# A change to a kernel

A Trainium2 kernel in Tile. Each change is traced through the code before it is run; then its result is given, and at the end why.

## The inputs

From the reference program:

~~~python
D_MODEL = 1024
BATCH = 1
SEQ = 512
DEPTH = 2
CHUNK = 64
HEAD_DIM = 64
QBLOCK = 128
ROPE_THETA = 10000.0
EPS = 1e-6
NEG = -1e30
A_HEADS = 8
IDX_HEADS = 4
IDX_DIM = 64
IDX_TOPK_MAX = 256
B_HEADS = 8
B_PAST_CHUNKS = 8
B_REL_CLIP = 256
C_HEADS = 8
D_HEADS = 8
D_KV_HEADS = 2
D_GROUP = D_HEADS // D_KV_HEADS
D_WINDOW = 128
D_WINDOW_CHUNKS = -(-D_WINDOW // CHUNK)
D_FF = 2816
CONV_WIDTH = 3
N_EVEN = (DEPTH + 1) // 2
N_ODD = DEPTH // 2
EVEN_SPLITS = (A_HEADS * HEAD_DIM, A_HEADS * HEAD_DIM, A_HEADS * HEAD_DIM,
               IDX_HEADS * IDX_DIM, IDX_DIM, IDX_HEADS,
               B_HEADS * HEAD_DIM, B_HEADS * HEAD_DIM, B_HEADS * HEAD_DIM)
ODD_SPLITS = (C_HEADS * HEAD_DIM, C_HEADS * HEAD_DIM, C_HEADS * HEAD_DIM, C_HEADS,
              D_HEADS * HEAD_DIM, D_KV_HEADS * HEAD_DIM, D_KV_HEADS * HEAD_DIM)
EVEN_IN = sum(EVEN_SPLITS)
ODD_IN = sum(ODD_SPLITS)
EVEN_OUT = (A_HEADS + B_HEADS) * HEAD_DIM
_drawn_inputs = setup_inputs
def setup_inputs(seed: int = 0) -> dict:
    key = jax.random.key(seed)
    ks = jax.random.split(key, 17)
    f32 = jnp.float32
    nrm = lambda k, shape, s: jax.random.normal(k, shape, f32) * s
    return {
        'x': nrm(ks[0], (BATCH, SEQ, D_MODEL), 1.0),
        'norm_mix_g': 1.0 + nrm(ks[1], (DEPTH, D_MODEL), 0.1),
        'norm_ffn_g': 1.0 + nrm(ks[2], (DEPTH, D_MODEL), 0.1),
        'norm_out_g': 1.0 + nrm(ks[3], (D_MODEL,), 0.1),
        'even_w_in': nrm(ks[4], (N_EVEN, D_MODEL, EVEN_IN), D_MODEL ** -0.5),
        'even_w_out': nrm(ks[5], (N_EVEN, EVEN_OUT, D_MODEL), EVEN_OUT ** -0.5),
        'idx_k_ln_g': 1.0 + nrm(ks[6], (N_EVEN, IDX_DIM), 0.1),
        'idx_k_ln_b': nrm(ks[7], (N_EVEN, IDX_DIM), 0.02),
        'rel_bias': nrm(ks[8], (N_EVEN, B_HEADS, 2 * B_REL_CLIP + 1), 0.5),
        'odd_w_in': nrm(ks[9], (N_ODD, D_MODEL, ODD_IN), D_MODEL ** -0.5),
        'odd_w_out': nrm(ks[10], (N_ODD, ODD_OUT, D_MODEL), ODD_OUT ** -0.5),
        'forget_b': jax.random.uniform(ks[11], (N_ODD, C_HEADS), f32, 1.0, 5.0),
        'sinks': nrm(ks[12], (N_ODD, D_HEADS), 1.0),
        'ffn_w_up': nrm(ks[13], (DEPTH, D_MODEL, 2 * D_FF), D_MODEL ** -0.5),
        'ffn_conv_w': nrm(ks[14], (DEPTH, CONV_WIDTH, 2 * D_FF), CONV_WIDTH ** -0.5),
        'ffn_conv_b': nrm(ks[15], (DEPTH, 2 * D_FF), 0.02),
        'ffn_w_down': nrm(ks[16], (DEPTH, D_FF, D_MODEL), D_FF ** -0.5),
    }
def setup_inputs(seed=0):
    import zlib
    import numpy as np
    out = dict(_drawn_inputs(seed))
    spreads = {}
    factors = {'idx_k_ln_b': 4.264, 'sinks': 8.0}
    for name, (base, spread) in spreads.items():
        noise = np.random.default_rng([zlib.crc32(name.encode()), seed]).standard_normal(out[name].shape)
        drawn = base * np.exp(spread * noise) if base else spread * noise
        out[name] = jnp.asarray(drawn.astype(out[name].dtype))
    for name, factor in factors.items():
        out[name] = (out[name] * factor).astype(out[name].dtype)
    return out
~~~

## The kernel

This version passes the check below. Parts that the changes do not touch are left out, as marked.

~~~python
from contextlib import ExitStack
import numpy as np
import concourse.bass as bass
import concourse.tile as tile
from concourse import mybir
from concourse.masks import make_identity
from concourse._compat import with_exitstack
F32 = mybir.dt.float32
F32R = mybir.dt.float32r
AF = mybir.ActivationFunctionType
OP = mybir.AluOpType
PSUM = bass.MemoryType.PSUM
D = 1024
SEQ = 512
NT = SEQ // 128
KD = D // 128
HD = 64
# ... lines 18 to 20 left out
BIG = 1e30
# ... lines 22 to 32 left out
    for nm in ("A1", "vA", "A2"):
# ... lines 34 to 53 left out
def ffn_plan(layer):
    plan = []
    for j in range(NFF):
        plan.append(("g", layer, j))
        plan.append(("u", layer, j))
    for g in range(NFF):
        plan.append(("w", layer, g))
    return plan
PLAN = stream_plan()
WIDE = [k for k in PLAN if k[0] not in ("i", "d")]
# ... lines 64 to 74 stand in the diff
    nc = tc.nc
    cp = ctx.enter_context(tc.tile_pool(name="const", bufs=1))
    hp = ctx.enter_context(tc.tile_pool(name="resid", bufs=1))
    xp = ctx.enter_context(tc.tile_pool(name="xt", bufs=1))
    wp = ctx.enter_context(tc.tile_pool(name="wts", bufs=4))
# ... lines 80 to 91 stand in the diff
    ident = cp.tile([128, 128], F32, name="ident")
    make_identity(nc, ident)
    ropeC = cp.tile([128, NT, 2, HD], F32, name="ropeC")
    ropeS = cp.tile([128, NT, 2, HD], F32, name="ropeS")
    ones = cp.tile([128, 128], F32, name="ones")
    R = cp.tile([128, SEQ], F32, name="R")
    lfh = cp.tile([128, 2, NT, 8], F32R, name="lfh")
    class Stream:
        def __init__(self):
            self.pos = 0
            self.ready = {}
# ... lines 103 to 129 left out
    class Later:
        def __init__(self):
            self.q = []
# ... lines 133 to 141 left out
        def drain(self):
            while self.q:
                self.q.pop(0)[1]()
    later = Later()
    def mm3(o, lh, ll, rh, rl, start, stop):
        nc.tensor.matmul(o, lh, rh, start=start, stop=False)
        nc.tensor.matmul(o, lh, rl, start=False, stop=False)
        nc.tensor.matmul(o, ll, rh, start=False, stop=stop)
    xT = [xp.tile([128, KD, SEQ], F32R, name=f"xT{i}") for i in range(2)]
# ... lines 151 to 154 left out
        nc.scalar.activation(dh, src, AF.Copy, scale=rs[:, t:t + 1])
# ... lines 156 to 158 left out
    def inv_root(dst, v):
        nc.scalar.activation(dst, v, AF.Sqrt, bias=epsc)
        nc.vector.reciprocal(dst, dst)
    nc.vector.memset(ones, 1.0)
    wt = bank("tp")
    for i in range(9):
        nc.tensor.matmul(wt[:, :128], ones, ones, start=i == 0, stop=i == 8)
    hold_ss = {}
    rs = cp.tile([128, NT], F32, name="rs")
# ... lines 168 to 185 stand in the diff
                eng = nc.vector if p == KD // 2 - 1 else nc.gpsimd
                eng.tensor_tensor(a2, a2, sq, OP.add)
        ss = hold_ss["t"] = sp.tile([128, SEQ], F32, name="scr2", tag="scr2", bufs=2)
# ... lines 189 to 196 stand in the diff
    def token_roots():
        pt = bank("tp", (128, NT))
        for t in range(NT):
            nc.tensor.matmul(pt[:, t:t + 1], hold_ss["t"][:, t * 128:(t + 1) * 128], ones[:, 0:1],
                             start=True, stop=True)
        inv_root(rs, pt)
    def roots(t0=0, t1=NT, copy=True):
        n = t1 - t0
        dg = sp.tile([128, NT, 128], F32, name="os", tag="os", bufs=1)
# ... lines 206 to 216 left out
    class Fill:
        def __init__(self):
            self.q = []
        def add(self, gens):
            self.q += list(gens)
            return self
        def step(self, n):
            while n > 0 and self.q:
                try:
                    next(self.q[0])
                    n -= 1
                except StopIteration:
                    self.q.pop(0)
        def run(self):
            while self.q:
                self.step(1)
    def run(gen):
        for _ in gen:
            pass
    def tok_group(name, ncol, evac):
        hold = {}
        def piece(t):
            if t == 0:
                hold["w"] = [W.get((name, g), ncol) for g in range(4)]
            ws = hold["w"]
            o = bank("acc")
            for k in range(KD):
                wh, wl = ws[k // 2]
                mm3(o[:, :ncol], xT[0][:, k, t * 128:(t + 1) * 128], xT[1][:, k, t * 128:(t + 1) * 128],
                    wh[:, k % 2, :], wl[:, k % 2, :], k == 0, k == KD - 1)
                if t == NT - 1:
                    W.ahead(min(2, k // 2))
                yield
            later.tick()
            evac(t, o[:, :ncol])
        return [piece(t) for t in range(NT)]
# ... lines 253 to 262 left out
    def chan_mm(o, ws, c0=0, c1=SEQ):
# ... lines 264 to 269 left out
    def rope(src, t, which, dst, nh):
# ... lines 271 to 279 left out
        else:
            n2 = nh // 2
            c = c[:, :, None, :].to_broadcast([128, 2, n2, HD])
            s = s[:, :, None, :].to_broadcast([128, 2, n2, HD])
# ... lines 284 to 287 left out
                    (v2[:, :, :, 32:64], sv[:, :, :, 0:32], s[:, :, :, 32:64])]
        for d, x, y in trip:
            nc.vector.tensor_tensor(d, x, y, OP.mult)
# ... lines 291 to 297 stand in the diff
            if (c // 2) not in hold:
                hold[c // 2] = W.get((name, c // 2), 128)
            return [x[:, 4 * (c % 2):4 * (c % 2) + 4] for x in hold[c // 2]]
        def mm(c, o, ks, c0=0, c1=SEQ):
            wh, wl = weights(c)
            for k in ks:
                y = ys(k)
                mm3(o[:, c0:c1], wh[:, k, :], wl[:, k, :], y[:, 0, c0:c1], y[:, 1, c0:c1], k == 0, k == 3)
# ... lines 306 to 311 left out
        def first():
# ... lines 313 to 322 left out
        def piece(c):
            if c % 2 == 0:
                W.ahead(2)
            o = bank("acc")
            yield from mm(c, o, range(4))
            done(c, o)
        return ([first()] if lead else []) + [piece(c) for c in range(KD) if c not in lead]
# ... lines 330 to 391 stand in the diff
            if e == 1:
# ... lines 393 to 422 stand in the diff
        return f
    def chan_pair(mp, qkey, kkey, store):
        def evac(dh, dl, o, f):
            v = sp.tile([128, SEQ], F32, name="os", tag="os", bufs=1)
            nc.vector.scalar_tensor_tensor(v, o, f, R, op0=OP.mult, op1=OP.mult)
            nc.scalar.activation(dh, v, AF.Copy)
            nc.gpsimd.tensor_tensor(dl, v, dh.bitcast(F32), OP.subtract)
        def q():
            qk = mp.tile([128, 2, 2, SEQ], F32R, name="qk", tag="qk", bufs=3)
# ... lines 432 to 437 left out
        def k():
            qk = store["qk"]
# ... lines 440 to 454 left out
    with ExitStack() as st:
        mp = st.enter_context(tc.tile_pool(name="mix0", bufs=1))
        cmask = mp.tile([128, 128], F32, name="cmask")
# ... lines 458 to 462 left out
        iq = mp.tile([128, 2, 2, SEQ], F32R, name="qk", tag="qk", bufs=3)
        ik = mp.tile([128, 2, 2, SEQ], F32R, name="qk", tag="qk", bufs=3)
# ... lines 465 to 481 left out
            def turn():
                pt = bank("tp", (128, 4, 128))
                for b in range(3):
                    nc.tensor.transpose(pt[:, b, :], qr[:, 2 * b:2 * b + 2].rearrange("p a d -> p (a d)"), ident)
                ts_ = slice(t * 128, (t + 1) * 128)
                hilo(iq[:, 0, :, ts_], iq[:, 1, :, ts_], pt[:, 0:2])
                hilo(ik[:, 0, 0, ts_], ik[:, 1, 0, ts_], pt[:, 2])
# ... lines 489 to 498 left out
        work = {}
        def idx_scores(i):
# ... lines 501 to 503 left out
            tmp = mp.tile([128, 2, 512], F32, name="P", tag="P", bufs=2)
            for hp in range(2):
                ss_ = [bank("s")[:, :w] for _ in range(2)]
                for pas, (x, y) in enumerate(((0, 0), (0, 1), (1, 0))):
                    for e in range(2):
                        r = slice(64 * e, 64 * e + 64)
                        nc.tensor.matmul(ss_[e], iq[r, x, hp, i * 128:w], ik[r, y, 0, 0:w],
                                         start=pas == 0, stop=pas == 2)
                for e in range(2):
                    hh = 2 * hp + e
                    rl = tmp[:, e, :w]
                    nc.scalar.activation(rl, ss_[e], AF.Relu)
                    if hh == 0:
                        nc.vector.tensor_scalar(wk, rl, wi[:, i, 0:1], 0.0, op0=OP.mult, op1=OP.add)
# ... lines 518 to 524 stand in the diff
            vb += 1
            if vb >= 2 and vb < 5:
                if vb == 2:
                    later.drain()
                idx_scores(vb - 1)
        def topk(i):
            wk = work[i]
            for r in range(TOPK // 8):
                m8 = smp.tile([128, 8], F32, name="m8", tag="m8")
                nc.vector.max(m8, wk)
                nc.vector.match_replace(wk, m8, wk, -3e38)
            nc.vector.tensor_scalar(wk, wk, -2e38, BIG, op0=OP.is_gt, op1=OP.mult)
            nc.gpsimd.memset(wk[0:64, 128 * i + 64:128 * i + 128], BIG)
        def bias_b(hh):
            def f():
                T = mp.tile([128, 512], F32, name="T", tag="T", bufs=2)
                nc.sync.dma_start(T, a["relb"][hh])
                nc.gpsimd.tensor_scalar(T, T, -1.0, 1.0, op0=OP.mult, op1=OP.mult)
                nc.gpsimd.memset(T[0:64, 448:512], BIG)
                return [T[:, 384 - 128 * i:512] for i in range(NT)]
            return f
        pairs = [{} for _ in range(8)]
        VA = {}
        qkA = {}
        def evac_vA(t, o):
            if t == 0:
                VA["t"] = mp.tile([128, NT, 8, 2, HD], F32R, name="VS", tag="VS", bufs=1)
            evac_v(VA["t"], 8)(t, o)
        def evac_A(half):
            def f(t, o):
                if t == 0:
                    for p in range(2):
                        qkA[2 * half + p] = mp.tile([128, 2, 2, SEQ], F32R, name="qk", tag="qk", bufs=3)
                qr = sp.tile([128, 8, HD], F32, name="scr2", tag="scr2", bufs=2)
                rope(o.rearrange("p (a d) -> p a d", a=8), t, slice(0, 2), qr, 8)
                def turn():
                    pt = bank("tp", (128, 2, 2, 128))
                    for b in range(4):
                        nc.tensor.transpose(pt[:, b // 2, b % 2, :],
                                            qr[:, 2 * b:2 * b + 2].rearrange("p a d -> p (a d)"), ident)
                    for p in range(2):
                        qk = qkA[2 * half + p]
                        ts_ = slice(t * 128, (t + 1) * 128)
                        hilo(qk[:, 0, :, ts_], qk[:, 1, :, ts_], pt[:, :, p, :])
                later.push(1, turn)
            return f
        for f in chan_pair(mp, ("qB", 0), ("kB", 0), pairs[0]):
            run(f)
        fill = Fill()
# ... lines 574 to 620 stand in the diff
            fp = st.enter_context(tc.tile_pool(name=f"ffn{layer}", bufs=1))
            cw = fp.tile([128, 192], F32, name="cw")[:, :4 * NC_FF].rearrange("p (a b) -> p a b", b=4)
            nc.sync.dma_start(cw, a["conv"][layer])
            act = [fp.tile([128, 2, SEQ], F32R, name=f"act{j}") for j in range(NFF)]
            def conv(o, c, dst):
                v = fp.tile([128, SEQ], F32, name="ov", tag="ov", bufs=2)
                nc.vector.tensor_tensor(v, o, R, OP.mult)
                nc.scalar.activation(dst, v, AF.Identity, scale=cw[:, c, 2:3], bias=cw[:, c, 3:4])
# ... lines 629 to 664 left out
            if layer:
                ws = [weights(KD - 1, k) for k in range(NFF)]
                for cols in (slice(0, 256), slice(256, 512)):
# ... lines 668 to 671 left out
                    add_resid(KD - 1, o, cols)
                    after(KD - 1, cols)
    sums = {}
    def lead_sums(cols):
        pt = sums["t"] = bank("tp", (128, NT))
        for t in range(cols.start // 128, cols.stop // 128):
            nc.tensor.matmul(pt[:, t:t + 1], hold_ss["t"][:, t * 128:(t + 1) * 128], ones[:, 0:1],
                             start=t * 128 == cols.start, stop=False)
# ... lines 680 to 700 stand in the diff
    load_rope()
    with ExitStack() as st:
        mp = st.enter_context(tc.tile_pool(name="mix1", bufs=1))
        fb = cp.tile([128, 8], F32, name="fb")
        nc.sync.dma_start(fb, a["forget_b"].partition_broadcast(128))
        nsink = cp.tile([128, 8], F32, name="nsink")
        sink = cp.tile([128, 8], F32, name="sink")
        nc.sync.dma_start(sink, a["sinks"].partition_broadcast(128))
# ... lines 709 to 712 left out
        nc.gpsimd.affine_select(out=trif, in_=trif, pattern=[[1, SEQ]], compare_op=OP.is_ge, fill=0.0,
                                base=0, channel_multiplier=-1)
        nc.vector.tensor_copy(tri, trif)
        kdT = mp.tile([128, 2, SEQ], F32R, name="kdT")
        VD = mp.tile([128, NT, 2, 2, HD], F32R, name="VD")
        zf = cp.tile([128, NT, 8], F32, name="zf")
        def evac_d(t, o):
# ... lines 720 to 723 left out
            def turn():
                pt = bank("tp", (128, 128))
                nc.tensor.transpose(pt, qr.rearrange("p a d -> p (a d)"), ident)
                hilo(kdT[:, 0, t * 128:(t + 1) * 128], kdT[:, 1, t * 128:(t + 1) * 128], pt)
# ... lines 728 to 739 left out
        nc.scalar.activation(e1, e1, AF.Ln, bias=1.0)
# ... lines 741 to 744 left out
        VC = mp.tile([128, NT, 8, 2, HD], F32R, name="VS", tag="VS", bufs=1)
        vC = tok_group("vC", 512, evac_v(VC, 8))
        run(vC[0])
        run(vC[1])
        pf = bank("acc")[:8, :]
        for j in range(NT):
            for b in range(2):
# ... lines 752 to 758 stand in the diff
        nc.vector.tensor_tensor(FTh[32:40], FT, FTh[0:8].bitcast(F32), OP.subtract)
        run(vC[2])
        nF = cp.tile([128, NT, 8], F32, name="nF")
        pt = bank("tp", (128, NT, 8))
        for t in range(NT):
            nc.tensor.transpose(pt[:, t, :], FT[:, t * 128:(t + 1) * 128], ident[:8, :8])
        nc.vector.tensor_scalar(nF, pt, -1.0, None, op0=OP.mult)
        run(vC[3])
# ... lines 767 to 776 stand in the diff
                for i in range(NT):
                    w = 128 * (i + 1)
                    G = Gt[:, 64 * i * (i + 1):64 * (i + 1) * (i + 2)]
                    nc.scalar.activation(G, pb[:, :w], AF.Identity, bias=nF[:, i, hh:hh + 1])
                    dg = G[:, i * 128:w]
                    nc.gpsimd.affine_select(out=dg, in_=dg, pattern=[[-1, 128]], compare_op=OP.is_ge,
                                            fill=BIG, base=0, channel_multiplier=1)
                    gs.append(G)
                return gs
            return f
        for f in chan_pair(mp, ("qC", 0), ("kC", 0), pairs[0]):
            run(f)
        fill = Fill()
        for p in range(1, 4):
            fill.add(chan_pair(mp, ("qC", p), ("kC", p), pairs[p]))
        qd = {}
        def evac_qd(t, o):
            if t == 0:
                for g in range(2):
                    qd[g] = mp.tile([128, 2, 2, SEQ], F32R, name="qk", tag="qk", bufs=3)
            qr = sp.tile([128, 8, HD], F32, name="scr2", tag="scr2", bufs=2)
            rope(o.rearrange("p (a d) -> p a d", a=8), t, 0, qr, 8)
            def turn():
                pt = bank("tp", (128, 4, 128))
                for b in range(4):
                    nc.tensor.transpose(pt[:, b, :], qr[:, 2 * b:2 * b + 2].rearrange("p a d -> p (a d)"), ident)
                ts_ = slice(t * 128, (t + 1) * 128)
                for g in range(2):
                    hilo(qd[g][:, 0, :, ts_], qd[g][:, 1, :, ts_], pt[:, 2 * g:2 * g + 2, :])
# ... lines 806 to 890 stand in the diff
                r = slice(64 * g, 64 * g + 64)
                nc.scalar.activation(Yd[r], o[64 * (1 - g):64 * (1 - g) + 64], AF.Copy)
                nc.vector.tensor_tensor(Yd[r], o[r], Yd[r], OP.add)
# ... lines 894 to 927 stand in the diff
    f = {k: np.ascontiguousarray(v) for k, v in inp.items()}
    w0, w1 = f["even_w_in"][0], f["odd_w_in"][0]
    wo0, wo1 = f["even_w_out"][0], f["odd_w_out"][0]
    up, dn = f["ffn_w_up"], f["ffn_w_down"]
    qa, ka, va, qi, ki, wi, qb, kb, vb = [int(v) for v in np.cumsum([0, 512, 512, 512, 256, 64, 4, 512, 512])]
    qc, kc, vc, fc, qd, kd, vd = [int(v) for v in np.cumsum([0, 512, 512, 512, 8, 512, 128])]
    def tok(w, g, cols):
        n = len(cols)
# ... lines 936 to 938 left out
    def blocks(w, ck):
        return np.concatenate([w[k * 128:(k + 1) * 128, c * 128:(c + 1) * 128] for c, k in ck], axis=1)
    def proj(w, g):
        return blocks(w, [(c, k) for c in (2 * g, 2 * g + 1) for k in range(4)])
# ... lines 943 to 946 left out
    def one(key):
        nm = key[0]
# ... lines 949 to 956 left out
        if nm in ("A1", "A2"):
# ... lines 958 to 1003 left out
    for nm, tab in (("ropeC", C), ("ropeS", S)):
        both = np.stack([tab * sc, tab], axis=1)
# ... lines 1006 to 1021 left out
~~~

## The check

Each version is built for the chip and then run in the instruction-level simulator with its race detector on. The run must end, and the outputs must be finite and agree with the reference within bounds. A version can fail by a data race, a semaphore race, a deadlock, NaN or inf, wrong values, a read of memory that it has not written, or a refusal by the build. The simulator fills memory that was never written with NaN and refuses most reads of bytes that still belong to an earlier tile. Tile gives a tile its slot at its first write; tiles of one tag take their slots in the order in which the code first writes them, while other ready work may be reordered; a deadlock over slots is found when the kernel is built.

## Change 1, to the kernel above

~~~diff
--- before.py
+++ after.py
@@ -64,11 +64,11 @@
 WIDE_AT = {k: i for i, k in enumerate(WIDE)}
 NI = 324
 ND = 264
-FILL_B = (9, 11, 9, 8, 8, 19, 8, 7)
-FILL_A = (22, 17, 10, 10, 11, 6, 5, 3)
-FILL_C = (6, 15, 11, 8, 8, 9, 7, 15)
-FILL_D = ((1, 1, 1, 1), (1, 1, 1, 1), (1, 1, 2, 0), (1, 1, 1, 1),
-          (1, 1, 1, 1), (1, 1, 1, 1), (0, 2, 2, 2), (1, 2, 2, 0))
+FILL_B = (8, 20, 21, 22, 22)
+FILL_A = (23, 30, 16, 14, 11)
+FILL_C = (6, 18, 16, 15, 12)
+FILL_D = (10, 9, 9, 9, 8)
+PARTS = (0, 20, 40, 50, 60, 72, 90, 100)
 X_TO_W = {1: 2, 3: 3, 5: 4}
 @with_exitstack
 def trunk(ctx, tc, a, out):
@@ -80,12 +80,12 @@
     sp = ctx.enter_context(tc.tile_pool(name="scr", bufs=2))
     smp = ctx.enter_context(tc.tile_pool(name="small", bufs=8))
     psum = ctx.enter_context(tc.tile_pool(name="psum", bufs=2, space=PSUM))
-    banks = {"acc": 3, "s": 3, "tp": 2}
+    banks = {"acc": 2, "s": 4, "tp": 2}
     def bank(tag, shape=(128, 512)):
         return psum.tile(list(shape), F32, name=tag, tag=tag, bufs=banks[tag])
-    h = hp.tile([128, KD, SEQ], F32, name="h")
+    H = {"h": hp.tile([128, KD, SEQ], F32, name="h", tag="h")}
     def load_x(c):
-        nc.sync.dma_start(h[:, c, :], a["x"][:, c, :])
+        nc.sync.dma_start(H["h"][:, c, :], a["x"][:, c, :])
     load_x(0)
     gT = cp.tile([128, 64], F32, name="gT")[:, :5 * KD].rearrange("p (a b) -> p a b", a=5)
     nc.sync.dma_start(gT, a["gains"])
@@ -168,18 +168,18 @@
     def squares(c):
         if c == 0:
             hold_ss["t"] = sp.tile([128, SEQ], F32, name="scr2", tag="scr2", bufs=2)
-            nc.scalar.activation(hold_ss["t"], h[:, 0, :], AF.Square, scale=1.0 / 32.0)
+            nc.scalar.activation(hold_ss["t"], H["h"][:, 0, :], AF.Square, scale=1.0 / 32.0)
             return
         ss = hold_ss["t"]
         sq = sp.tile([128, SEQ], F32, name="os", tag="os", bufs=1)
-        nc.scalar.activation(sq, h[:, c, :], AF.Square, scale=1.0 / 32.0)
+        nc.scalar.activation(sq, H["h"][:, c, :], AF.Square, scale=1.0 / 32.0)
         eng = nc.vector if c == KD - 1 else nc.gpsimd
         eng.tensor_tensor(ss, ss, sq, OP.add)
     def squares_ahead():
         a2 = None
         for p in range(KD // 2):
             sq = sp.tile([128, 2, SEQ], F32, name="scr", tag="scr")
-            nc.scalar.activation(sq, h[:, 2 * p:2 * p + 2, :], AF.Square, scale=1.0 / 32.0)
+            nc.scalar.activation(sq, H["h"][:, 2 * p:2 * p + 2, :], AF.Square, scale=1.0 / 32.0)
             if a2 is None:
                 a2 = sq
             else:
@@ -189,8 +189,8 @@
         nc.vector.tensor_tensor(ss, a2[:, 0], a2[:, 1], OP.add)
     def absorb(c, n, sq=True):
         g = gT[:, n, c:c + 1]
-        nc.scalar.activation(xT[0][:, c, :], h[:, c, :], AF.Copy, scale=g)
-        nc.vector.scalar_tensor_tensor(xT[1][:, c, :], h[:, c, :], g, xT[0][:, c, :].bitcast(F32),
+        nc.scalar.activation(xT[0][:, c, :], H["h"][:, c, :], AF.Copy, scale=g)
+        nc.vector.scalar_tensor_tensor(xT[1][:, c, :], H["h"][:, c, :], g, xT[0][:, c, :].bitcast(F32),
                                        op0=OP.mult, op1=OP.subtract)
         if sq:
             squares(c)
@@ -291,7 +291,7 @@
         for d in (dst if isinstance(dst, list) else [dst]):
             nc.gpsimd.tensor_tensor(d, t1, t2, OP.add)
     def add_resid(c, o, cols=slice(0, SEQ)):
-        nc.vector.tensor_tensor(h[:, c, cols], o[:, cols], h[:, c, cols], OP.add)
+        nc.vector.tensor_tensor(H["h"][:, c, cols], o[:, cols], H["h"][:, c, cols], OP.add)
     def out_half(name, ys, after=None, lead=(), cut=SEQ):
         hold = {}
         def weights(c):
@@ -330,62 +330,82 @@
     def load_rope():
         nc.sync.dma_start(ropeC, a["ropeC"])
         nc.sync.dma_start(ropeS, a["ropeS"])
-    class Head:
+    class Pair:
         def __init__(self, mp, job, ybufs):
             self.mp, self.job, self.ybufs = mp, job, ybufs
-            self.where = {}
-        def begin(self):
-            self.nm = smp.tile([128, NT], F32, name="nm", tag="s4")
-            self.sm = smp.tile([128, NT], F32, name="sm", tag="s4")
-            P = self.mp.tile([128, 1280], F32, name="P", tag="P", bufs=2)
-            self.L = [P[:, 64 * i * (i + 1):64 * (i + 1) * (i + 2)] for i in range(NT)]
+            self.where = [{}, {}]
+            self.L, self.nm, self.sm = [None] * 2, [None] * 2, [None] * 2
+            self.o = [None] * 2
         def score(self):
-            qk, r0 = self.job["qk"], self.job["r0"]
-            both = bank("s")
-            self.s = [both[:, 0:128], both[:, 128:384], bank("s")[:, :384], bank("s")]
-            for i, s in enumerate(self.s):
+            qk = self.job["qk"]
+            one = bank("tp")
+            two = [bank("s") for _ in range(2)]
+            three = [bank("s") for _ in range(2)]
+            self.s = [[two[e][:, 0:128], one[:, 256 * e:256 * e + 256], two[e][:, 128:512], three[e]]
+                      for e in range(2)]
+            todo = []
+            for e, order in ((0, (1, 2, 0, 3)), (1, (2, 0, 3, 1))):
+                at = 0
+                for i in order:
+                    for n, (b, c) in enumerate(((0, 0), (0, 1), (1, 0))):
+                        todo.append((at, e, i, n, b, c))
+                        at += i + 1
+            last = None
+            for _, e, i, n, b, c in sorted(todo):
                 w = 128 * (i + 1)
-                q0, q1 = [qk[r0:r0 + 64, b, 0, i * 128:w] for b in range(2)]
-                k0, k1 = [qk[r0:r0 + 64, b, 1, 0:w] for b in range(2)]
-                mm3(s, q0, q1, k0, k1, True, True)
-        def soft(self, i):
-            s = self.s[i]
-            L, nm, sm = self.L[i], self.nm[:, i:i + 1], self.sm[:, i:i + 1]
-            nc.vector.tensor_tensor_reduce(out=L, in0=s, in1=self.job["bias"][i], scale=1.0, scalar=3e38,
-                                           op0=OP.add, op1=OP.min, accum_out=nm)
-            nc.scalar.activation(L, L, AF.Exp, scale=-1.0, bias=nm, accum_out=sm)
-            nc.vector.reciprocal(sm, sm)
-            nc.gpsimd.tensor_scalar(L, L, sm, 1.0, op0=OP.mult, op1=OP.mult)
-        def turn(self, pk):
+                r = slice(64 * e, 64 * e + 64)
+                ins = nc.tensor.matmul(self.s[e][i], qk[r, b, 0, i * 128:w], qk[r, c, 1, 0:w],
+                                       start=n == 0, stop=n == 2)
+                if last is not None:
+                    tc.keep_in_program_order(ins)
+                last = ins
+        def begin(self, e):
+            self.nm[e] = smp.tile([128, NT], F32, name="nm", tag="s4")
+            self.sm[e] = smp.tile([128, NT], F32, name="sm", tag="s4")
+            P1 = self.mp.tile([128, 256], F32, name="P1", tag="P1", bufs=4)
+            self.L[e] = [None, P1, None, None]
+        def rest(self, e):
+            P = self.mp.tile([128, 1024], F32, name="P", tag="P", bufs=2)
+            self.L[e][0], self.L[e][2], self.L[e][3] = P[:, 0:128], P[:, 128:512], P[:, 512:1024]
+        def soft(self, e, rows):
+            for i in rows:
+                L, nm, sm = self.L[e][i], self.nm[e][:, i:i + 1], self.sm[e][:, i:i + 1]
+                nc.vector.tensor_tensor_reduce(out=L, in0=self.s[e][i], in1=self.job["bias"][e][i], scale=1.0,
+                                               scalar=3e38, op0=OP.add, op1=OP.min, accum_out=nm)
+                nc.scalar.activation(L, L, AF.Exp, scale=-1.0, bias=nm, accum_out=sm)
+                nc.vector.reciprocal(sm, sm)
+                nc.gpsimd.tensor_scalar(L, L, sm, 1.0, op0=OP.mult, op1=OP.mult)
+        def turn(self, e, n):
+            pk = ([0], [1, 3], [2])[n]
             pt = bank("tp")
             off = 0
             at = {}
             for j in pk:
                 at[j] = off
                 for i in range(j, NT):
-                    nc.tensor.transpose(pt[:, off:off + 128], self.L[i][:, j * 128:(j + 1) * 128], ident)
+                    nc.tensor.transpose(pt[:, off:off + 128], self.L[e][i][:, j * 128:(j + 1) * 128], ident)
                     off += 128
-            th = self.mp.tile([128, 512], F32R, name="PTh", tag="PTh", bufs=3)
-            tl = self.mp.tile([128, 512], F32R, name="PTl", tag="PTl", bufs=3)
+            w, tag, bufs = (256, "PS", 1) if n == 2 else (512, "PT", 2)
+            th = self.mp.tile([128, w], F32R, name=tag + "h", tag=tag + "h", bufs=bufs)
+            tl = self.mp.tile([128, w], F32R, name=tag + "l", tag=tag + "l", bufs=bufs)
             hilo(th[:, :off], tl[:, :off], pt[:, :off])
             for j in pk:
-                self.where[j] = (th, tl, at[j])
-        def av(self, js, first, last):
-            if first:
-                self.o = bank("acc")
-            for j in js:
-                th, tl, off = self.where[j]
-                n = 512 - 128 * j
-                v = self.job["V"][:, j].rearrange("p a d -> p (a d)")
-                st, sp_ = first and j == js[0], last and j == js[-1]
-                nc.tensor.matmul(self.o[:, j * 128:512], v, th[:, off:off + n], start=st, stop=False)
-                nc.tensor.matmul(self.o[:, j * 128:512], v, tl[:, off:off + n], start=False, stop=sp_)
-        def store(self):
-            job, o = self.job, self.o
-            e = job["e"]
+                self.where[e][j] = (th, tl, at[j])
+        def av(self, e, n):
+            if n == 0:
+                self.o[e] = bank("tp")
+            o = self.o[e]
+            for j in ([0, 1, 3], [2])[n]:
+                th, tl, off = self.where[e][j]
+                w = 512 - 128 * j
+                v = self.job["V"](e)[:, j].rearrange("p a d -> p (a d)")
+                nc.tensor.matmul(o[:, j * 128:512], v, th[:, off:off + w], start=j == 0, stop=False)
+                nc.tensor.matmul(o[:, j * 128:512], v, tl[:, off:off + w], start=False, stop=j == 2)
+        def store(self, e):
+            job, o = self.job, self.o[e]
             if e == 0:
-                job["pair"]["Y"] = self.mp.tile([128, 512], F32, name="Y", tag="Y", bufs=self.ybufs)
-            Y = job["pair"]["Y"]
+                job["Y"] = self.mp.tile([128, 512], F32, name="Y", tag="Y", bufs=self.ybufs)
+            Y = job["Y"]
             r = slice(64 * e, 64 * e + 64)
             nc.scalar.activation(Y[r], o[64 * (1 - e):64 * (1 - e) + 64], AF.Copy)
             nc.vector.tensor_tensor(Y[r], o[r], Y[r], OP.add)
@@ -393,30 +413,53 @@
                 y = job["pair"]["y"] = self.mp.tile([128, 2, 512], F32R, name="yT", tag="yT",
                                                     bufs=5 if self.ybufs == 2 else 4)
                 hilo(y[:, 0], y[:, 1], Y)
-    def weave(prev, cur, fill, n):
-        parts = [n * (i + 1) // 3 - n * i // 3 for i in range(3)]
+    def weave(prev, cur, fill, n, mid=None):
+        cut = [n * p // 100 for p in PARTS]
+        parts = [b - a for a, b in zip(cut, cut[1:])]
+        if prev is not None:
+            prev.turn(0, 0)
         if cur is not None:
-            cur.begin()
             cur.score()
-            cur.soft(0)
+            for e in range(2):
+                cur.begin(e)
+                cur.soft(e, (1,))
         if prev is not None:
-            prev.turn([0])
-        if cur is not None:
-            cur.soft(1)
-        if prev is not None:
-            prev.turn([1, 3])
-        if cur is not None:
-            cur.soft(2)
-            cur.soft(3)
+            prev.turn(0, 1)
         fill.step(parts[0])
         if prev is not None:
-            prev.turn([2])
-            prev.av([0, 1, 3], True, False)
+            prev.turn(0, 2)
+        if cur is not None:
+            cur.rest(0)
+            cur.soft(0, (2, 0, 3))
+        if prev is not None:
+            prev.av(0, 0)
         fill.step(parts[1])
         if prev is not None:
-            prev.av([2], False, True)
-            prev.store()
+            prev.av(0, 1)
+            prev.store(0)
+        if mid is not None:
+            mid(0)
         fill.step(parts[2])
+        if prev is not None:
+            prev.turn(1, 0)
+        fill.step(parts[3])
+        if prev is not None:
+            prev.turn(1, 1)
+        fill.step(parts[4])
+        if prev is not None:
+            prev.turn(1, 2)
+        if cur is not None:
+            cur.rest(1)
+            cur.soft(1, (2, 0, 3))
+        if prev is not None:
+            prev.av(1, 0)
+        if mid is not None:
+            mid(1)
+        fill.step(parts[5])
+        if prev is not None:
+            prev.av(1, 1)
+            prev.store(1)
+        fill.step(parts[6])
     def evac_v(VS, nh):
         def f(t, o):
             hilo_s(VS[:, t, :, 0, :], VS[:, t, :, 1, :], o.rearrange("p (h d) -> p h d", h=nh), t)
@@ -518,7 +561,7 @@
                     else:
                         nc.vector.scalar_tensor_tensor(wk, rl, wi[:, i, hh:hh + 1], wk, op0=OP.mult, op1=OP.add)
             nc.gpsimd.memset(wk[0:64, w - 64:w], -BIG)
-        VB = mp.tile([128, NT, 8, 2, HD], F32R, name="VS", tag="VS", bufs=1)
+        VB = hp.tile([128, NT, 8, 2, HD], F32R, name="VB", tag="h")
         vb = 0
         for f in tok_group("vB", 512, evac_v(VB, 8)):
             run(f)
@@ -574,47 +617,40 @@
         for p in range(1, 4):
             fill.add(chan_pair(mp, ("qB", p), ("kB", p), pairs[p]))
         fill.add(tok_group("A1", 512, evac_A(0)))
-        items = [("B", hh, FILL_B[hh]) for hh in range(8)] + \
-                [("A", hh, FILL_A[hh]) for hh in range(8)]
+        fill.add(tok_group("vA", 512, evac_vA))
+        fill.add(tok_group("A2", 512, evac_A(1)))
+        fill.add(out_half("oB", lambda k: pairs[k]["y"]))
         pend = None
-        nb = {0: bias_b(0)()}
-        fill.step(4)
-        for kind, hh, steps in items:
-            p = hh // 2
-            if kind == "B":
-                job = dict(qk=pairs[p]["qk"], r0=64 * (hh % 2), e=hh % 2, pair=pairs[p],
-                           V=VB[:, :, hh], bias=nb.pop(hh))
-                if hh < 7:
-                    nb[hh + 1] = bias_b(hh + 1)()
-            else:
-                if hh == 0:
-                    fill.run()
-                    for i in (1, 2, 3):
-                        topk(i)
-                    fill.add(tok_group("vA", 512, evac_vA))
-                    fill.add(tok_group("A2", 512, evac_A(1)))
-                    fill.step(9)
-                    later.drain()
-                    steps -= 9
-                if hh == 4:
-                    fill.run()
-                    fill.add(out_half("oB", lambda k: pairs[k]["y"]))
-                    fill.step(5)
-                    later.drain()
-                    steps -= 5
-                job = dict(qk=qkA[p], r0=64 * (hh % 2), e=hh % 2, pair=pairs[4 + p],
-                           bias=[cmask, work[1], work[2], work[3]])
-            head = Head(mp, job, 2)
-            if kind == "A" and hh == 1:
-                fill.step(8)
-                pend.job["V"] = VA["t"][:, :, 0]
-                steps -= 8
-            weave(pend, head, fill, steps)
-            if kind == "A" and hh >= 1:
-                job["V"] = VA["t"][:, :, hh]
-            pend = head
+        nb = {hh: bias_b(hh)() for hh in range(2)}
+        fill.step(FILL_B[0])
+        def next_b(p):
+            def f(e):
+                if p < 3:
+                    nb[2 * p + 2 + e] = bias_b(2 * p + 2 + e)()
+            return f
+        for p in range(4):
+            job = dict(qk=pairs[p]["qk"], pair=pairs[p], V=lambda e, p=p: VB[:, :, 2 * p + e],
+                       bias=[nb.pop(2 * p + e) for e in range(2)])
+            cur = Pair(mp, job, 2)
+            weave(pend, cur, fill, FILL_B[p + 1], next_b(p))
+            pend = cur
+        for i in (1, 2, 3):
+            topk(i)
+        later.drain()
+        for p in range(4):
+            if p == 2:
+                later.drain()
+            job = dict(qk=qkA[p], pair=pairs[4 + p], V=lambda e, p=p: VA["t"][:, :, 2 * p + e],
+                       bias=[[cmask, work[1], work[2], work[3]]] * 2)
+            cur = Pair(mp, job, 2)
+            weave(pend, cur, fill, FILL_A[p])
+            if p == 0:
+                H["h"] = hp.tile([128, KD, SEQ], F32, name="h", tag="h")
+                for c in range(KD):
+                    load_x(c)
+            pend = cur
         fill.add(out_half("oA", lambda k: pairs[4 + k]["y"], after=lambda c: absorb(c, 1), lead=(0, 1, 2)))
-        weave(pend, None, fill, 11)
+        weave(pend, None, fill, FILL_A[4])
         fill.run()
     def ffn(layer, after):
         with ExitStack() as st:
@@ -680,21 +716,21 @@
     def finish(c, cols):
         if c < KD - 1:
             squares(c)
-            nc.scalar.activation(h[:, c, :], h[:, c, :], AF.Copy, scale=gT[:, 4, c:c + 1])
+            nc.scalar.activation(H["h"][:, c, :], H["h"][:, c, :], AF.Copy, scale=gT[:, 4, c:c + 1])
             return
         w = cols.stop - cols.start
         t0, t1 = cols.start // 128, cols.stop // 128
         pt = sums["t"]
         sq = sp.tile([128, SEQ], F32, name="os", tag="os", bufs=1)
-        nc.scalar.activation(sq[:, cols], h[:, c, cols], AF.Square, scale=1.0 / 32.0)
+        nc.scalar.activation(sq[:, cols], H["h"][:, c, cols], AF.Square, scale=1.0 / 32.0)
         for t in range(t0, t1):
             nc.tensor.matmul(pt[:, t:t + 1], sq[:, t * 128:(t + 1) * 128], ones[:, 0:1], start=False,
                              stop=t == t1 - 1)
-        nc.scalar.activation(h[:, c, cols], h[:, c, cols], AF.Copy, scale=gT[:, 4, c:c + 1])
+        nc.scalar.activation(H["h"][:, c, cols], H["h"][:, c, cols], AF.Copy, scale=gT[:, 4, c:c + 1])
         inv_root(rs[:, t0:t1], pt[:, t0:t1])
         r = roots(t0, t1, False)[:, :w]
         for c0, c1 in ((0, 1), (1, 3), (3, 5), (5, 8)):
-            v = h[:, c0:c1, cols]
+            v = H["h"][:, c0:c1, cols]
             nc.vector.tensor_tensor(v, v, r[:, None, :].to_broadcast([128, c1 - c0, w]), OP.mult)
             nc.sync.dma_start(out[:, cols.start // 256, c0:c1, :], v)
     ffn(0, lambda c, cols: absorb(c, 2))
@@ -752,7 +788,7 @@
                 nc.tensor.matmul(pf[:, j * 128:], lfh[:, b, j, :], tri[:, :512 - 128 * j],
                                  start=(j == 0 and b == 0), stop=(j == NT - 1 and b == 1))
         FT = mp.tile([8, SEQ], F32, name="FT", tag="Y")
-        FTh = mp.tile([40, SEQ], F32R, name="FTh")
+        FTh = mp.tile([128, SEQ], F32R, name="FTh")
         nc.vector.memset(FTh.bitcast(F32), 0.0)
         nc.vector.tensor_copy(FT, pf)
         nc.vector.tensor_copy(FTh[0:8], FT)
@@ -767,10 +803,10 @@
         pairs = [{} for _ in range(4)]
         def bias_c(hh):
             def f():
-                sel = mp.tile([40, 128], F32R, name="sel", tag="sel", bufs=1)
-                nc.vector.tensor_tensor(sel, ident[:40, hh:hh + 1].to_broadcast([40, 128]),
-                                        ident[:40, 32 + hh:33 + hh].to_broadcast([40, 128]), OP.add)
-                pb = bank("tp")
+                sel = mp.tile([128, 128], F32R, name="sel", tag="sel", bufs=1)
+                nc.vector.tensor_tensor(sel, ident[:, hh:hh + 1].to_broadcast([128, 128]),
+                                        ident[:, 32 + hh:33 + hh].to_broadcast([128, 128]), OP.add)
+                pb = bank("s")
                 nc.tensor.matmul(pb, sel, FTh, start=True, stop=True)
                 gs = []
                 Gt = mp.tile([128, 1280], F32, name="G", tag="G")
@@ -806,85 +842,101 @@
             later.push(1, turn)
         fill.add(tok_group("qD", 512, evac_qd))
         pend = None
-        nb = {0: bias_c(0)()}
-        fill.step(2)
-        for hh in range(8):
-            p = hh // 2
-            job = dict(qk=pairs[p]["qk"], r0=64 * (hh % 2), e=hh % 2, pair=pairs[p],
-                       V=VC[:, :, hh], bias=nb.pop(hh))
-            head = Head(mp, job, 1)
-            weave(pend, head, fill, FILL_C[hh])
-            if hh < 7:
-                nb[hh + 1] = bias_c(hh + 1)()
-            pend = head
-        fill.run()
+        nb = {hh: bias_c(hh)() for hh in range(2)}
+        fill.step(FILL_C[0])
+        def next_c(p):
+            def f(e):
+                if p < 3:
+                    nb[2 * p + 2 + e] = bias_c(2 * p + 2 + e)()
+            return f
+        for p in range(4):
+            job = dict(qk=pairs[p]["qk"], pair=pairs[p], V=lambda e, p=p: VC[:, :, 2 * p + e],
+                       bias=[nb.pop(2 * p + e) for e in range(2)])
+            cur = Pair(mp, job, 1)
+            weave(pend, cur, fill, FILL_C[p + 1], next_c(p))
+            pend = cur
         Yds = {}
         dmask = mp.tile([128, 256], F32, name="dmask", tag="G")
         nc.gpsimd.memset(dmask, 0.0)
         nc.gpsimd.memset(dmask[0:64, 192:256], BIG)
         nc.gpsimd.memset(dmask[64:128, 0:64], BIG)
         class Unit:
-            def __init__(self, i, g):
-                self.i, self.g = i, g
+            def __init__(self, i):
+                self.i = i
                 self.nk = 256 if i else 128
                 self.blocks = [i - 1, i] if i else [0]
-            def begin(self):
-                self.nm = smp.tile([128, 4], F32, name="nm", tag="s4")
-                self.sm = smp.tile([128, 4], F32, name="sm", tag="s4")
-                self.es = smp.tile([128, 4], F32, name="es", tag="s4")
-                self.P = mp.tile([128, 4, 256], F32, name="P", tag="P", bufs=2)
-                self.pts = []
-            def score(self, u):
-                i, g, nk = self.i, self.g, self.nk
+                self.nm, self.sm, self.es, self.P = [None] * 2, [None] * 2, [None] * 2, [None] * 2
+                self.pts, self.o = [[], []], [None] * 2
+            def score(self):
+                i, nk = self.i, self.nk
                 k0 = (i + 1) * 128 - nk
-                r = slice(64 * g, 64 * g + 64)
-                s = bank("s", (128, 2, 256))
-                qt = qd[u]
-                for e in range(2):
-                    mm3(s[:, e, :nk], qt[r, 0, e, i * 128:(i + 1) * 128], qt[r, 1, e, i * 128:(i + 1) * 128],
-                        kdT[r, 0, k0:k0 + nk], kdT[r, 1, k0:k0 + nk], True, True)
-                for e in range(2):
-                    j = 2 * u + e
-                    L = self.P[:, j, :nk]
-                    nc.vector.tensor_tensor_reduce(out=L, in0=s[:, e, :nk], in1=dmask[:, 256 - nk:256],
-                                                   scale=1.0, scalar=nsink[:, 4 * g + j:4 * g + j + 1],
-                                                   op0=OP.add, op1=OP.min, accum_out=self.nm[:, j:j + 1])
-                    nc.scalar.activation(L, L, AF.Exp, scale=-1.0, bias=self.nm[:, j:j + 1],
-                                         accum_out=self.sm[:, j:j + 1])
-                c = slice(2 * u, 2 * u + 2)
-                es, sm = self.es[:, c], self.sm[:, c]
-                nc.vector.tensor_tensor(es, self.nm[:, c], sink[:, 4 * g + 2 * u:4 * g + 2 * u + 2], OP.add)
-                nc.scalar.activation(es, es, AF.Exp)
-                nc.vector.tensor_tensor(sm, sm, es, OP.add)
-                nc.vector.reciprocal(sm, sm)
-                for e in range(2):
-                    j = 2 * u + e
-                    L = self.P[:, j, :nk]
-                    if j == 3:
-                        nc.scalar.activation(L, L, AF.Copy, scale=self.sm[:, j:j + 1])
-                    else:
-                        nc.gpsimd.tensor_scalar(L, L, self.sm[:, j:j + 1], 1.0, op0=OP.mult, op1=OP.mult)
-            def turn(self, n):
+                qs = slice(i * 128, (i + 1) * 128)
+                self.s = [[bank("s", (128, 2, 256)) for _ in range(2)] for _ in range(2)]
+                last = None
+                for u in range(2):
+                    for e in range(2):
+                        for n, (b, c) in enumerate(((0, 0), (0, 1), (1, 0))):
+                            for g in range(2):
+                                r = slice(64 * g, 64 * g + 64)
+                                ins = nc.tensor.matmul(self.s[u][g][:, e, :nk], qd[u][r, b, e, qs],
+                                                       kdT[r, c, k0:k0 + nk], start=n == 0, stop=n == 2)
+                                if last is not None:
+                                    tc.keep_in_program_order(ins)
+                                last = ins
+            def begin(self, g):
+                self.nm[g] = smp.tile([128, 4], F32, name="nm", tag="s4")
+                self.sm[g] = smp.tile([128, 4], F32, name="sm", tag="s4")
+                self.es[g] = smp.tile([128, 4], F32, name="es", tag="s4")
+            def rest(self, g):
+                self.P[g] = mp.tile([128, 4, 256], F32, name="P", tag="P", bufs=2)
+            def soft(self, g, rows):
+                nk = self.nk
+                if rows == (1,):
+                    return
+                for u in range(2):
+                    for e in range(2):
+                        j = 2 * u + e
+                        L = self.P[g][:, j, :nk]
+                        nc.vector.tensor_tensor_reduce(out=L, in0=self.s[u][g][:, e, :nk],
+                                                       in1=dmask[:, 256 - nk:256], scale=1.0,
+                                                       scalar=nsink[:, 4 * g + j:4 * g + j + 1],
+                                                       op0=OP.add, op1=OP.min, accum_out=self.nm[g][:, j:j + 1])
+                        nc.scalar.activation(L, L, AF.Exp, scale=-1.0, bias=self.nm[g][:, j:j + 1],
+                                             accum_out=self.sm[g][:, j:j + 1])
+                    c = slice(2 * u, 2 * u + 2)
+                    es, sm = self.es[g][:, c], self.sm[g][:, c]
+                    nc.vector.tensor_tensor(es, self.nm[g][:, c], sink[:, 4 * g + 2 * u:4 * g + 2 * u + 2], OP.add)
+                    nc.scalar.activation(es, es, AF.Exp)
+                    nc.vector.tensor_tensor(sm, sm, es, OP.add)
+                    nc.vector.reciprocal(sm, sm)
+                    for e in range(2):
+                        j = 2 * u + e
+                        L = self.P[g][:, j, :nk]
+                        if j == 3:
+                            nc.scalar.activation(L, L, AF.Copy, scale=self.sm[g][:, j:j + 1])
+                        else:
+                            nc.gpsimd.tensor_scalar(L, L, self.sm[g][:, j:j + 1], 1.0, op0=OP.mult, op1=OP.mult)
+            def turn(self, g, n):
                 if n >= len(self.blocks):
                     return
                 pt = bank("tp", (128, 4, 128))
                 for j in range(4):
-                    nc.tensor.transpose(pt[:, j, :], self.P[:, j, n * 128:(n + 1) * 128], ident)
-                th = mp.tile([128, 4, 128], F32R, name="PTh", tag="PTh", bufs=3)
-                tl = mp.tile([128, 4, 128], F32R, name="PTl", tag="PTl", bufs=3)
+                    nc.tensor.transpose(pt[:, j, :], self.P[g][:, j, n * 128:(n + 1) * 128], ident)
+                th = mp.tile([128, 4, 128], F32R, name="PTh", tag="PTh", bufs=2)
+                tl = mp.tile([128, 4, 128], F32R, name="PTl", tag="PTl", bufs=2)
                 hilo(th, tl, pt)
-                self.pts.append((th, tl))
-            def av(self, n):
+                self.pts[g].append((th, tl))
+            def av(self, g, n):
                 if n >= len(self.blocks):
                     return
                 if n == 0:
-                    self.o = bank("acc", (128, 4, 128))
-                th, tl = self.pts[n]
-                v = VD[:, self.blocks[n], self.g].rearrange("p a d -> p (a d)")
-                nc.tensor.matmul(self.o, v, th, start=n == 0, stop=False)
-                nc.tensor.matmul(self.o, v, tl, start=False, stop=n == len(self.blocks) - 1)
-            def store(self):
-                i, g, o = self.i, self.g, self.o
+                    self.o[g] = bank("tp", (128, 4, 128))
+                th, tl = self.pts[g][n]
+                v = VD[:, self.blocks[n], g].rearrange("p a d -> p (a d)")
+                nc.tensor.matmul(self.o[g], v, th, start=n == 0, stop=False)
+                nc.tensor.matmul(self.o[g], v, tl, start=False, stop=n == len(self.blocks) - 1)
+            def store(self, g):
+                i, o = self.i, self.o[g]
                 if g == 0:
                     Yds[i] = mp.tile([128, 4, 128], F32, name="Y", tag="Y")
                 Yd = Yds[i]
@@ -894,34 +946,16 @@
                 if g == 1:
                     c = slice(i * 128, (i + 1) * 128)
                     hilo(ydt[:, :, 0, c], ydt[:, :, 1, c], Yd)
-        last, pend = pend, Unit(0, 0)
-        pend.begin()
-        pend.score(0)
-        last.turn([0])
-        pend.score(1)
-        last.turn([1, 3])
-        later.drain()
-        last.turn([2])
-        last.av([0, 1, 3, 2], True, True)
-        last.store()
-        ydt = mp.tile([128, 4, 2, SEQ], F32R, name="VS", tag="VS", bufs=1)
-        fill.add(out_half("oC", lambda k: pairs[k]["y"]))
-        fill.add(out_half("oD", lambda k: ydt[:, k], after=lambda c: absorb(c, 3), lead=(0, 1, 2), cut=256))
-        units = [Unit(i, g) for i in range(NT) for g in range(2)][1:]
-        for n, u in enumerate(units + [None]):
-            parts = FILL_D[n]
-            if u is not None:
-                u.begin()
-                u.score(0)
-                u.score(1)
-            pend.turn(0)
-            pend.turn(1)
-            fill.step(parts[0] + parts[1])
-            pend.av(0)
-            pend.av(1)
-            pend.store()
-            fill.step(parts[2] + parts[3])
-            pend = u
+        for i in range(NT + 1):
+            if i == 1:
+                ydt = mp.tile([128, 4, 2, SEQ], F32R, name="VS", tag="VS", bufs=1)
+                fill.add(out_half("oC", lambda k: pairs[k]["y"]))
+                fill.add(out_half("oD", lambda k: ydt[:, k], after=lambda c: absorb(c, 3), lead=(0, 1, 2), cut=256))
+            if i == 3:
+                later.drain()
+            cur = Unit(i) if i < NT else None
+            weave(pend, cur, fill, FILL_D[i])
+            pend = cur
         fill.run()
     ffn(1, finish)
 def _layout(inp):
~~~

### Trace

1. The diff, hunk by hunk.
 - Constants: `FILL_*` become five entries each, and `PARTS` is new.
 - PSUM tags: `acc` 3 to 2, `s` 3 to 4, `tp` stays 2.
 - `h` becomes `H["h"]` with tag "h" in pool `resid` (bufs=1). `load_x`, `squares`, `squares_ahead`, `absorb`, `add_resid` and `finish` follow it.
 - `Head` becomes `Pair`: scores in 4 `s` banks and one `tp` bank; tags P, P1, PTh/PTl, PSh/PSl; `av` in `tp`.
 - `weave` is reordered and gains `mid`.
 - `VB` moves into tag "h". The layer-0 loop runs over pairs, and x is loaded again after A pair 0.
 - `FTh` and `sel` grow to 128 partitions; `pb` moves from `tp` to `s`.
 - The C loop runs over pairs, with two biases made ahead. `Unit` handles both g, and the D loop uses `weave`.

2. PSUM total: 2+4+2 = 8 banks, and the Trainium skill's PSUM page gives 8 banks of 2 KiB per partition. In `Pair.score`, `one` holds two 256-column rows (2 KiB). `two[e]` holds 128+384 columns and `three[e]` 512. Each fits a bank.

3. Shared banks and start flags. Do `start=n == 0` groups in one bank destroy each other? The skill says that a first matmul clears written-bits over the bank on the quadrants written, so an open group there would be overwritten.
 - `two[0]` holds i=0 and i=2 of e=0. Their `at` values are 6, 9, 12 for i=2 and 15, 16, 17 for i=0, so one closes before the other opens.
 - `two[1]`: i=2 at 0, 3, 6 and i=0 at 9, 10, 11. Also disjoint.
 - `one`: e=0 i=1 at 0, 2, 4 and e=1 i=1 at 24, 26, 28. Disjoint.
 `tc.keep_in_program_order(ins)` asks for that order, so the sums survive.

4. SBUF per partition. P goes from 2×5120 to 2×4096 (-2048). P1 adds 4×1024 (+4096). PT goes from 2×3×2048 = 12288 to 2×2×2048 + 2×1024 = 10240 (-2048). Net 0 in mix0. In mix1 `FTh` and `sel` keep the same bytes per partition. `VB` is 4·8·2·64·4 = 16384 bytes, equal to `h` at 8·512·4.

5. Tag "h" with one slot. Old h must be dead before VB, VB before the new h, and `add_resid` must not reach old h. If chan_pair generators take 8 steps each (their lines are left out), q/k for three pairs is 48 and A1, vA, A2 are 32 each, so oB would start at step 144. Steps taken when `H["h"]` is replaced: 8+20+21+22+22+23 = 116. The replacement precedes oB. VB's last read is `prev.av(1, 1)` of B pair 3 in that same weave, before `load_x`. No crossing is visible.

6. Layer-0 biases. `nb = {hh: bias_b(hh)() for hh in range(2)}` takes two tiles of tag "T", which says `bufs=2`. `mid(0)` makes the next one after `cur.soft(0, (2, 0, 3))`, and `mid(1)` after `cur.soft(1, (2, 0, 3))`. Two slots hold exactly the two live biases.

7. Layer-1 biases. `nb = {hh: bias_c(hh)() for hh in range(2)}` calls f twice before any score. Each call makes `Gt = mp.tile([128, 1280], F32, name="G", tag="G")` with no bufs, in `tile_pool(name="mix1", bufs=1)`. So G has one slot. The old loop made bias hh+1 only after `weave` had issued all the reads of bias hh; now G0 and G1 are both wanted at once.

8. Is that only a delay? G1's first write, `nc.scalar.activation(G, pb[:, :w], AF.Identity, ...)`, must wait until G0 is released, hence until every `in1=self.job["bias"][e][i]` read for e=0 is done, rows 1, 2, 0, 3. Those reads come later in the code but could be scheduled earlier, provided that nothing they need waits for G1. Their inputs are score banks, P1 and P.

9. The score banks. `pb = bank("s")` now shares the tag with the scores. Trip by trip on the 4 `s` slots:
 - pb0 is written, G0 is evacuated from it, and pb0 is released.
 - pb1 is written by `nc.tensor.matmul(pb, sel, FTh, ...)`. It is still unread, because its four activations all write G1, so it holds one slot.
 - `Pair.score` for pair 0 first writes its `s` tiles in the order two[1] (at 0), two[0] (at 6), three[1] (at 12), three[0] (at 18). The first three take the three remaining slots.
 - three[0] needs a fourth slot.

10. Which slot can come free for three[0]?
 - pb1: needs the G1 activations, hence G0 released, hence `soft(0, ...)` row 3, which reads `three[0]`. That closes a cycle.
 - two[1] and three[1]: freed only by e=1's rows 2, 0, 3, which read bias G1. The same wait.
 - two[0]: its readers are e=0 rows 2 and 0, with bias G0. These can run once P is available, since P has two slots and the TensorE groups for i=2 and i=0 end at 12 and 17. So two[0] can be released and three[0] takes that slot.
 Step 9's shortage is therefore not yet a cycle, if the P tile and the score order allow it.

11. Following that escape: the matmul order before three[0] at 18. Sorted, the entries up to 17 touch `one`, two[1], two[0] and three[1] (at 12 and 16), all of which have slots. So i=2 and i=0 of e=0 complete. `soft(0, (1,))` needs `one` and P1, and G0 is present. `rest(0)` gives P, and rows 2 and 0 run on G0. two[0] goes free, three[0] is written at 18, 22, 26, row 3 runs, G0 is released, G1 is filled and pb1 is released. The `one` write for e=1 i=1 at 24 needs no new bank. With free reordering pair 0 gets through, so this trip alone does not settle it.

12. Next trip, p=1, over `mid` of p=0. `next_c(0)(0)` makes G2 with pb2 in `s`, after `soft(0, ...)` and before `soft(1, (2, 0, 3))` in code. G2 waits for G1's release, i.e. e=1 rows 1, 2, 0, 3, whose banks `one`, two[1] and three[1] are already written. pb2 takes a freed bank and blocks none of them. Then `next_c(0)(1)` makes G3 with pb3, while G2 stays live until pair 1's e=0 softmax. pb3 again holds one `s` bank during pair 1's score, as in step 9, and step 11's route again frees two[0].

13. What else lies between? In pair 1's weave, `prev.turn(0, 0)` and `prev.turn(0, 1)` use `tp` (2 slots), and `one = bank("tp")` is held from score until both i=1 rows are done. Row 1 of e=1 reads G3, and `soft(1, (1,))` must wait for G3. So `one` stays held until G2 is released, after e=0 row 3. Meanwhile `prev.turn` and `prev.av(0, 0)` share the other `tp` slot. The e=0 rows need P: `rest(0)` of pair 1 takes the slot of pair 0's P for e=0, released by `prev.turn(0, 2)`. turn(0, 1) and turn(0, 2) each take the other `tp` slot briefly, evacuate to PT and PS, and release. PTh has two slots, for n=0 and n=1, and PS one, so all three fit. No cycle closes there either.

14. `acc` with two slots. `out_half(..., lead=(0, 1, 2))` keeps three partial outputs: `FILL_A[4]` = 11 gives parts 2, 2, 1, 1, 1, 2, 2, nine steps before `store(1)`. Three chunks by three k is nine, so three open groups wait for pairs[7]'s y. The body of `first()` is left out, so which bank tag they use cannot be read. If it is `acc`, the third first write waits for a release that comes only after k=3 of an earlier lead. FFN's uses are also left out.

15. D: four `s` tiles per unit, `tp` for turns and av. `FILL_D` is 10, 9, 9, 9, 8. `Unit.turn(g, 2)` returns early, and `av(g, 1)` returns for i=0. `sel` and `FTh` contract over 128 rows; `FTh` is zeroed first by `nc.vector.memset(FTh.bitcast(F32), 0.0)`, so the rows beyond 40 are finite.

16. Weighing. G's one slot for two live biases, with pb1 in the score tag, leaves only the step 11 route, which depends on the scheduler reaching later e=0 work past blocked first writes. The `acc` cut against three leads is the other slot hazard. Values, start flags and space close. Both hazards end as waits over slots, found at the build, so the forecast is a deadlock with moderate confidence.

Verdict before the run: it deadlocks (chance of passing: 42 in 100).

### Result

The version failed with a data race.

~~~text
PsumBankConflict: PSUM bank conflict (core 0): PE WRITE(tp_743) and the earlier PE WRITE(tp_743) both use PSUM bank 1, partitions 0-31, and nothing orders them: the earlier instruction is PE instruction #331 and engine PE is only synchronized with PE instructions through #302. PSUM collision: two Tensor Engine matmuls from different row tiles (stationary operands at SBUF partitions 0 and 64, tiling mode 64x128) write the same PSUM bank quadrant (partitions 0-127 and 0-127) without ordering. The PE array runs different row tiles of one tiling mode concurrently; on trn2 this is NRT error 1004 (PSUM_COLLISION) at 4 or more fp32 columns per matmul and silently wrong sums at 1-2 columns.
Prior Instruction I-752 :  PE Matmult out=[dt.float32@tp_743_set:[[512, 128], [1, 256]]] in=[dt.float32r@qk_638_set+512:[[2048, 64], [1, 256]], dt.float32r@qk_638_set+1152:[[2048, 64], [1, 128]]] start_tensor_calc=False stop_tensor_calc=True tile_size=(64, 128) tile_position=(0, 0) 
Current Instruction I-768 :  PE Matmult out=[dt.float32@tp_743_set+256:[[512, 128], [1, 256]]] in=[dt.float32r@qk_638_set+131584:[[2048, 64], [1, 256]], dt.float32r@qk_638_set+131200:[[2048, 64], [1, 128]]] start_tensor_calc=True stop_tensor_calc=False tile_size=(64, 128) tile_position=(64, 0) 
~~~

## Trying a fix

The message names two score matmuls on `tp_743`. I-752 writes columns 0-255 from partition 0, with stop set: e=0, i=1 at 4. I-768 writes columns 256-511 from partition 64, with start set: e=1, i=1 at 24. The change's `one = bank("tp")` gives both heads one bank. Disjoint columns and `keep_in_program_order` do not help: queue order does not order different row tiles. Each head needs its own bank there; `two[e]`, `three[e]` and Unit's `s[u][g]` have that already. Two `tp` banks suffice, but at 24 the second would be first written behind three[0], which in layer 1 can wait for P, thus for `prev.turn(0, 2)`, whose `tp` write would queue behind it. Putting i=1 first for e=1 too removes that circle.

~~~diff
--- before.py
+++ after.py
@@ -339,11 +339,11 @@
         def score(self):
             qk = self.job["qk"]
-            one = bank("tp")
+            one = [bank("tp") for _ in range(2)]
             two = [bank("s") for _ in range(2)]
             three = [bank("s") for _ in range(2)]
-            self.s = [[two[e][:, 0:128], one[:, 256 * e:256 * e + 256], two[e][:, 128:512], three[e]]
+            self.s = [[two[e][:, 0:128], one[e][:, 0:256], two[e][:, 128:512], three[e]]
                       for e in range(2)]
             todo = []
-            for e, order in ((0, (1, 2, 0, 3)), (1, (2, 0, 3, 1))):
+            for e, order in ((0, (1, 2, 0, 3)), (1, (1, 2, 0, 3))):
                 at = 0
                 for i in order:
~~~

No score bank then takes both row tiles. In each `two[e]`, i=2 closes at 12 before i=0 opens at 15. PSUM stays at 8 banks. The new risk is a slot deadlock: both `tp` slots hold scores until e=0 row 1 is read, and in layer 1 the e=1 row waits for the single G slot. One `tp` slot then serves `prev.turn`, as before. The scheduler must still pass blocked scores, so a pass is likely, not sure. Chance of passing: 70 in 100.

The patched version passed the check.

The run confirms that a bank per row tile clears the conflict and that the patch builds; the patched version was not run on a chip. The patch cures the fault and keeps `Pair`'s interleaving. It gives up a shared `tp` bank: `prev.turn(0, 1)` now waits for a row-1 read. Neither the circle described above nor the need for the reordering is proven.

## Why change 1 failed

The rule is on the Trainium skill's PSUM page: different row tiles must not write one bank at the same time, and software must synchronize them. `tc.keep_in_program_order(ins)` adds queue order only. In the kernel before, `Head` scored one head, hence one `r0`, per bank, and `idx_scores` still takes a bank per e.

Chip harm is unclear. The skill gives error 1004 for overlapping writes, but also says that matmuls start and end in program order, and 15 others lie between this pair; not run.

The trace in hindsight. Step 3 went wrong. It called the two i=1 groups in `one` "Disjoint" and closed with "so the sums survive". It tested only written-bits and took queue order to be enough for two writers of a bank. The skill's PSUM page, which that step used for the flags, gives the row-tile rule. The `at` values themselves recount correctly.

Step 16 was false in predicting a deadlock: a deadlock over slots is found at the build, and this version reached the simulator. Steps 11 and 13 had found a way through; the conclusion set them aside.

Neither G's one slot (steps 7 to 13) nor the `acc` count (step 14) was a deadlock: the failing version was built, and the patched version passed with both unchanged.

To carry over. When a change mixes matmuls of different row tiles, such as operands that start at partitions 0 and 64, list the row tile of every writer of each PSUM bank and quadrant. Where two row tiles of one tiling mode meet in a bank and quadrant, give each its own bank, or make the later writes wait until the earlier ones have completed; disjoint columns and program order on TensorE do not satisfy the rule.
